# A change to a kernel

A Trainium2 kernel in Tile for eight cores. Each change is traced through the code before it is run; then its result is given, and at the end why.

## The inputs

From the reference program:

~~~python
D_MODEL = 1024
BATCH = 1
SEQ = 256
DEPTH = 2
N_A = DEPTH // 2
N_B = DEPTH - N_A
GLA_HEADS = 4
GLA_KD = D_MODEL // 2
GLA_VD = D_MODEL
GLA_DK = GLA_KD // GLA_HEADS
GLA_DV = GLA_VD // GLA_HEADS
GLA_RANK = 16
GLA_TAU = 16.0
GLA_CHUNK = 64
FOX_HEADS = 16
FOX_HEAD_DIM = 64
FOX_WIDTH = FOX_HEADS * FOX_HEAD_DIM
FOX_BLOCK = 128
D_FF = 2816
PLE_DIM = 256
LN_EPS = 1e-5
DEEPNORM_ALPHA = (2 * DEPTH) ** 0.25
DEEPNORM_BETA = (8 * DEPTH) ** -0.25
kernel_name = "yoco_gla_fox_macaron_deepnorm"
_drawn_inputs = setup_float32
def setup_float32(seed: int = 0) -> dict:
    key = jax.random.key(0)
    ks = jax.random.split(key, 32)
    f32 = jnp.float32
    def nrm(k, shape, fan_in, scale=1.0):
        return jax.random.normal(k, shape, f32) * (scale * fan_in ** -0.5)
    def gain(k, shape):
        return 1.0 + 0.02 * jax.random.normal(k, shape, f32)
    def bias(k, shape):
        return 0.02 * jax.random.normal(k, shape, f32)
    gla_in_width = 2 * GLA_KD + 2 * GLA_VD + GLA_RANK
    return {
        "x": jax.random.normal(ks[0], (BATCH, SEQ, D_MODEL), f32),
        "p": jax.random.normal(ks[1], (DEPTH, BATCH, SEQ, PLE_DIM), f32),
        "ffn1_w_in": nrm(ks[2], (DEPTH, D_MODEL, 2 * D_FF), D_MODEL),
        "ffn1_w_out": nrm(ks[3], (DEPTH, D_FF, D_MODEL), D_FF, DEEPNORM_BETA),
        "ln1_g": gain(ks[4], (DEPTH, D_MODEL)),
        "ln1_b": bias(ks[5], (DEPTH, D_MODEL)),
        "gla_w_in": nrm(ks[6], (N_A, D_MODEL, gla_in_width), D_MODEL),
        "gla_w_a2": nrm(ks[7], (N_A, GLA_RANK, GLA_KD), GLA_RANK),
        "gla_b_a": bias(ks[8], (N_A, GLA_KD)),
        "gla_gn_g": gain(ks[9], (N_A, GLA_VD)),
        "gla_gn_b": bias(ks[10], (N_A, GLA_VD)),
        "gla_w_o": nrm(ks[11], (N_A, GLA_VD, D_MODEL), GLA_VD, DEEPNORM_BETA),
        "fox_w_kvf": nrm(ks[12], (D_MODEL, 2 * FOX_WIDTH + FOX_HEADS), D_MODEL),
        "fox_b_f": 2.0 + 2.0 * jax.random.uniform(ks[13], (FOX_HEADS,), f32),
        "fox_w_in": nrm(ks[14], (N_B, D_MODEL, 2 * FOX_WIDTH), D_MODEL),
        "fox_w_o": nrm(ks[15], (N_B, FOX_WIDTH, D_MODEL), FOX_WIDTH, DEEPNORM_BETA),
        "ln2_g": gain(ks[16], (DEPTH, D_MODEL)),
        "ln2_b": bias(ks[17], (DEPTH, D_MODEL)),
        "ffn2_w_in": nrm(ks[18], (DEPTH, D_MODEL, 2 * D_FF), D_MODEL),
        "ffn2_w_out": nrm(ks[19], (DEPTH, D_FF, D_MODEL), D_FF, DEEPNORM_BETA),
        "ple_w_gate": nrm(ks[20], (DEPTH, D_MODEL, D_MODEL), D_MODEL),
        "ple_w_proj": nrm(ks[21], (DEPTH, PLE_DIM, D_MODEL), PLE_DIM, DEEPNORM_BETA),
        "ln3_g": gain(ks[22], (DEPTH, D_MODEL)),
        "ln3_b": bias(ks[23], (DEPTH, D_MODEL)),
    }
def setup_float32(seed=0):
    import zlib
    import numpy as np
    out = dict(_drawn_inputs(seed))
    spreads = {}
    factors = {'gla_w_a2': 2.913,
     'gla_b_a': 8.0,
     'gla_gn_g': 26.735,
     'gla_gn_b': 27.406,
     'fox_b_f': 30.576}
    for name, (base, spread) in spreads.items():
        noise = np.random.default_rng([zlib.crc32(name.encode()), seed]).standard_normal(out[name].shape)
        drawn = base * np.exp(spread * noise) if base else spread * noise
        out[name] = __import__('jax').numpy.asarray(drawn.astype(out[name].dtype))
    for name, factor in factors.items():
        out[name] = (out[name] * factor).astype(out[name].dtype)
    return out
def setup_inputs():
    return {k: jnp.asarray(v).astype(jnp.bfloat16) for k, v in setup_float32(0).items()}
~~~

## The kernel

This version passes the check below. Parts that the changes do not touch are left out, as marked.

~~~python
import heapq
from concourse import mybir
import concourse.bass as bass
from concourse.masks import make_identity, make_lower_triangular, make_upper_triangular
G = [list(range(8))]
AF = mybir.ActivationFunctionType
OP = mybir.AluOpType
BF = mybir.dt.bfloat16
F32 = mybir.dt.float32
I32 = mybir.dt.int32
CORES = ("core_a", "core_b", "hbm")
ALPHA = 4.0 ** 0.25
EPS = 1e-5
NEG = -1.0e9
OFF = 5.5
SETL, SETS = "natural_log_exp_and_others", "silu_and_others"
# ... lines 17 to 27 left out
class Kernel:
    def __init__(self, tc, ins, outs):
        self.tc, self.nc, self.ins, self.out = tc, tc.nc, ins, outs[0]
    def load(self, eng, out, in_):
        ins = eng.dma_start(out=out, in_=in_)
        lst = self.loads
        if eng is self.nc.sync and self.window and len(lst) >= self.window:
# ... lines 35 to 38 left out
        if eng is self.nc.sync:
# ... lines 40 to 51 left out
    def build(self):
        tc, nc, ins = self.tc, self.nc, self.ins
        self.loads, self.window = [], 8
        with tc.sbuf_pool(name="const", bufs=1) as cp, tc.sbuf_pool(name="work", bufs=2) as wp, \
                tc.psum_pool(name="psum", bufs=1) as pp:
            self.cp, self.wp, self.pp = cp, wp, pp
            T = lambda shape, dt, name: cp.tile(shape, dt, name=name)
# ... lines 59 to 63 left out
            for key in ("10", "20", "11", "21"):
                self.ffw[key] = T([128, 8, 2, 352], BF, f"ffw{key}")
                self.ffo[key] = T([128, 3, 1024], BF, f"ffo{key}")
            self.load_ffn("ffn1", 0, self.ffw["10"], self.ffo["10"])
            nc.scalar.dma_start(out=x_sb[1][:], in_=ins["x"][0, 128:256, :])
            self.lnp = T([128, 3, 2, 2, 8], BF, "lnp")
            for i in range(3):
                for j, c in enumerate("gb"):
                    self.load(nc.sync, self.lnp[:, i, j, :, :], ins[f"ln{i+1}_{c}"].rearrange("l (p k) -> p l k", p=128))
# ... lines 73 to 95 left out
            self.wgate = T([128, 2, 1024], BF, "wgate")
            self.wproj = T([128, 2, 256], BF, "wproj")
            self.p_sb = T([128, 2, 2, 256], BF, "p_sb")
            self.load(nc.sync, self.p_sb[:].rearrange("t l h n -> t (l h) n"), ins["p"].rearrange("l o (h t) n -> t (l o h) n", t=128))
            self.load(nc.sync, self.wproj[:], ins["ple_w_proj"].rearrange("l (p k) n -> p l (k n)", p=128))
            self.load(nc.sync, self.wgate[:, 0], ins["ple_w_gate"][0].rearrange("(p k) n -> p (k n)", p=128))
            self.load_ffn("ffn2", 0, self.ffw["20"], self.ffo["20"])
            fk = ins["fox_w_kvf"].rearrange("(p k) n -> p k n", p=128)
            fi = ins["fox_w_in"][0].rearrange("(p k) n -> p k n", p=128)
            self.fk = T([128, 8, 128], BF, "fk")
            self.fv = T([128, 8, 130], BF, "fv")
            self.fq = T([128, 8, 128], BF, "fq")
            self.fg = T([128, 8, 128], BF, "fg")
            self.fwo = T([128, 1024], BF, "fwo")
            self.bfr = T([128, 2], BF, "bfr")
            self.load(nc.sync, self.fv[:, :, 128:130], fk[:, :, bass.ds(self.pS * 2 + 2048, 2)])
            self.load(nc.sync, self.fv[:, :, 0:128], fk[:, :, bass.ds(self.pS * 128 + 1024, 128)])
            self.load(nc.sync, self.fk[:], fk[:, :, bass.ds(self.pS * 128, 128)])
            self.load(nc.sync, self.bfr[:], ins["fox_b_f"][bass.ds(self.pS * 2, 2)].unsqueeze(0).to_broadcast([128, 2]))
            self.load_ffn("ffn1", 1, self.ffw["11"], self.ffo["11"])
            self.load(nc.sync, self.fq[:], fi[:, :, bass.ds(self.pS * 128, 128)])
            self.load(nc.sync, self.fg[:], fi[:, :, bass.ds(self.pS * 128 + 1024, 128)])
            self.load(nc.sync, self.fwo[:], ins["fox_w_o"][0])
            self.load(nc.sync, self.wgate[:, 1], ins["ple_w_gate"][1].rearrange("(p k) n -> p (k n)", p=128))
            self.load_ffn("ffn2", 1, self.ffw["21"], self.ffo["21"])
            E = mybir.EngineType
            ORD = {E.PE, E.Activation, E.DVE, E.Pool}
            man = tc.manual_schedule(engines=ORD)
            man.__enter__()
            self.pV = nc.vector.partition_id()
            self.pT = nc.tensor.partition_id()
            warm = T([128, 512], BF, "warm")
            nc.vector.memset(warm[:], 0.0)
            self.ident = T([128, 128], BF, "ident")
            make_identity(nc, self.ident[:])
            self.ident2 = T([128, 3, 128], BF, "ident2")
            identf = T([128, 128], F32, "identf")
            nc.vector.tensor_copy(identf[:], self.ident[:])
            hi = float(1.4140625)
            nc.vector.tensor_scalar(self.ident2[:, 0, :], identf[:], hi, None, op0=OP.mult)
            nc.vector.tensor_scalar(self.ident2[:, 1, :], identf[:], ALPHA - hi, None, op0=OP.mult)
            nc.vector.tensor_scalar(self.ident2[:, 2, :], identf[:], 0.5, None, op0=OP.mult)
            self.own = T([128, 2, 128], BF, "own")
            nc.vector.memset(self.own[:], 0.0)
            nc.vector.tensor_copy(self.own[:, bass.ds(self.pV // 4, 1), :], self.ident2[:, 2:3, :])
            self.sel = T([128, 16], BF, "sel")
            self.selw = T([128, 4, 16], F32, "selw")
            iv = identf[:].rearrange("p (j t) -> p j t", t=16)
            nc.vector.tensor_tensor(self.selw[:], iv[:, 0:4, :], iv[:, 4:8, :], op=OP.add)
            nc.vector.tensor_tensor(self.selw[:, 0:2, :], self.selw[:, 0:2, :], self.selw[:, 2:4, :], op=OP.add)
            nc.vector.tensor_tensor(self.sel[:], self.selw[:, 0, :], self.selw[:, 1, :], op=OP.add)
            self.ones = T([128, 128], BF, "ones")
            nc.vector.memset(self.ones[:], 1.0 / 1024.0)
            self.one = T([1, 128], BF, "one")
            nc.vector.memset(self.one[:], 1.0)
            self.eps = T([128, 1], F32, "eps")
            nc.vector.memset(self.eps[:], EPS)
            self.zeros = T([128, 64], BF, "zeros")
            nc.vector.memset(self.zeros[:], 0.0)
            self.tri = T([128, 256], BF, "tri")
            nc.gpsimd.memset(self.tri[:], 1.0)
            nc.gpsimd.affine_select(out=self.tri[:, 0:128], in_=self.tri[:, 0:128], compare_op=OP.is_ge, fill=0.0,
                                    base=0, pattern=[[1, 128]], channel_multiplier=-1)
            self.neg = T([128, 128], BF, "neg")
            nc.gpsimd.memset(self.neg[:], 0.0)
            nc.gpsimd.affine_select(out=self.neg[:], in_=self.neg[:], compare_op=OP.is_ge, fill=NEG,
                                    base=0, pattern=[[-1, 128]], channel_multiplier=1)
            self.rmask = T([128, 128], F32, "rmask")
            nc.gpsimd.memset(self.rmask[:], 1.0)
            nc.gpsimd.memset(self.rmask[:, 0:1], 0.0)
            nc.gpsimd.memset(self.rmask[:, 64:65], 0.0)
            self.jV = (self.pV % 2) * 128
            self.lnf = T([128, 3, 2, 2, 8], F32, "lnf")
            self.gnf = T([128, 2], F32, "gnf")
            self.bff = T([128, 2], F32, "bff")
            self.a2a = [[T([128, 1024], BF, f"a2a{s}_{h}") for h in range(2)] for s in range(6)]
            self.ag = [[T([128, 8, 128], BF, f"ag{s}_{h}") for h in range(2)] for s in range(6)]
            shared = [t[:] for s in range(6) for h in range(2) for t in (self.a2a[s][h], self.ag[s][h])]
            self.kT = T([128, 256], BF, "kT")
            self.vS = [T([128, 128], BF, f"vS{h}") for h in range(2)]
            self.nl = T([128, 2, 2, 2], BF, "nl")
            self.fl = T([128, 2, 2], F32, "fl")
            self.gstate = T([128, 256], BF, "gstate")
            self.wz = T([128, 8, 128], BF, "wz")
            self.stage = [0, 0]
            man.__exit__(None, None, None)
            with tc.collective(replica_groups=G, shared_outs=shared, sems=24) as cc:
# ... lines 183 to 225 stand in the diff
            if k4 == 0:
                nc.vector.tensor_copy(x0[:, 0:4, :], ps[:])
# ... lines 228 to 264 stand in the diff
        def up(ps, j, b, k, start, stop):
            c = slice(b * 128, b * 128 + M[b])
            nc.tensor.matmul(ps[0:M[b], j, :], w[:, k, 0, c], xs(k), start=start, stop=False)
            nc.tensor.matmul(ps[0:M[b], j + 1, :], w[:, k, 1, c], xs(k), start=False, stop=stop)
        def act(ps, j, b):
            m = M[b]
            nc.scalar.activation(sil[b][0:m], ps[0:m, j, :], AF.Silu)
            nc.vector.scalar_tensor_tensor(hT[b][0:m], sil[b][0:m], 0.5, ps[0:m, j + 1, :], op0=OP.mult, op1=OP.mult)
        if first and h == 0:
# ... lines 274 to 385 stand in the diff
        sem = cc.sems[(s * 2 + h) * 2 + 1]
        ev = self.ag[s][h]
        n = cc.remote_dma_broadcast_einops(ev[:], xn[:].rearrange("p t k -> p (t k)"), remote_sem=sem, repeat="R p f -> S p R f")
        cc.wait_inc(sem, n, acquire=[ev[:]])
# ... lines 390 to 396 stand in the diff
        nc.scalar.activation(a[:], src, AF.Abs)
# ... lines 398 to 517 stand in the diff
            lf = self.sb([128, 2, 2], F32, "lf", h)
# ... lines 519 to 540 stand in the diff
            L = Ls[e]
            nc.tensor.matmul(L[:, 0:nk], nl[:, 0, e, 0:1].to_broadcast([128, 128]), self.tri[:, 0:nk], start=True, stop=False)
            nc.tensor.matmul(L[:, 0:nk], nl[:, 0, e, 1:2].to_broadcast([128, 128]), self.tri[:, 0:nk], **kw)
            if h == 1:
# ... lines 545 to 600 stand in the diff
            dst = o[:, :, z * 4:z * 4 + 4].rearrange("t p k -> t k p")
            if z == 0:
                nc.vector.tensor_copy(dst, ps[:])
# ... lines 604 to 609 stand in the diff
~~~

## The check

Each version is built for the chip and then run in the instruction-level simulator with its race detector on. The run must end, and the outputs must be finite and agree with the reference within bounds. A version can fail by a data race, a semaphore race, a deadlock, NaN or inf, wrong values, a read of memory that it has not written, or a refusal by the build. The simulator fills memory that was never written with NaN and refuses most reads of bytes that still belong to an earlier tile. Tile gives a tile its slot at its first write; tiles of one tag take their slots in the order in which the code first writes them, while other ready work may be reordered; a deadlock over slots is found when the kernel is built.

## Change 1, to the kernel above

~~~diff
--- before.py
+++ after.py
@@ -183,43 +183,75 @@
                 self.cc = cc
                 with tc.manual_schedule(engines=ORD):
                     nc.scalar.preload_act_table_set(SETS)
-                    wps = self.ps([128, 512], F32, "warmp", "T")
-                    for i in range(4):
-                        nc.tensor.matmul(wps[:], warm[:, 0:128], warm[:], start=True, stop=True)
+                    self.warm = warm
+                    self.fill(4)
                     self.x0, self.xown, self.xs = [None, None], [None, None], [None, None]
-                    self.merge([self.half(0), self.half(1), self.prep()], [0.0, OFF + 1.9, 6.5])
-    def merge(self, gens, starts):
-        q = [(s, i) for i, s in enumerate(starts)]
-        heapq.heapify(q)
-        while q:
-            t, i = heapq.heappop(q)
+                    self.merge([self.half(0), self.half(1), self.prep(), self.pprep()])
+    def merge(self, gens):
+        self.locks, self.ltime, self.free, self.done = {}, {}, {}, set()
+        nxt = {}
+        for i, g in enumerate(gens):
+            nxt[i] = next(g)
+        while nxt:
+            best = None
+            for i, (eng, dur, ready, acq, pri) in nxt.items():
+                if any((l not in self.done) if l[0] == "@" else self.locks.get(l, i) != i for l in acq):
+                    continue
+                st = max([ready, self.free.get(eng, 0.0)] + [self.ltime.get(l, 0.0) for l in acq])
+                if best is None or (st - pri, i) < best[0]:
+                    best = ((st - pri, i), st, i)
+            assert best is not None, (self.locks, nxt)
+            _, st, i = best
+            eng, dur, ready, acq, pri = nxt[i]
+            if eng == "PE" and "T" not in self.locks and self.free.get("PE", 0.0) > 5.0:
+                gap = st - max(self.free["PE"], self.ltime.get("T", 0.0))
+                if gap > 0.8:
+                    self.fill(min(int((gap - 0.3) / 0.27), 10))
+            for l in acq:
+                if l[0] != "@":
+                    self.locks[l] = i
+            self.free[eng] = st + dur
+            self.cur = i
             try:
-                dt = next(gens[i])
-                heapq.heappush(q, (t + dt, i))
+                nxt[i] = gens[i].send(st + dur)
             except StopIteration:
-                pass
+                del nxt[i]
+    def fill(self, n):
+        ps = self.ps([128, 512], F32, "warmp", "T")
+        for i in range(n):
+            self.nc.tensor.matmul(ps[:], self.warm[:, 0:128], self.warm[:], start=True, stop=True)
+    def seg(self, eng, dur, ready, *acq, pri=0.0):
+        t = yield (eng, dur, ready, acq, pri)
+        return t
+    def rel(self, lock, t):
+        assert self.locks.pop(lock) == self.cur
+        self.ltime[lock] = t
     def prep(self):
         nc = self.nc
-        nc.vector.tensor_scalar(self.lnf[:, :, 0], self.lnp[:, :, 0], 0.375, None, op0=OP.mult)
-        nc.vector.tensor_copy(self.lnf[:, :, 1], self.lnp[:, :, 1])
+        t = yield from self.seg("PE", 0.6, 12.0, "T")
         tp = self.ps([16, 8, 128], BF, "wtp", "T")
         for k in range(8):
             nc.tensor.transpose(tp[:, k, :], self.wa[:, k, :], self.ident[:])
         waT = self.sb([16, 8, 128], BF, "waT", 0)
         nc.vector.tensor_copy(waT[:], tp[:])
         nc.vector.tensor_copy(self.gnf[:], self.gn[:])
-        yield 0.8
+        self.rel("T", t + 0.7)
+        t += 0.9
         for z in range(2):
+            t = yield from self.seg("PE", 0.25, t, "T")
             wp = self.ps([128, 4, 128], F32, "wzp", "T")
             for k in range(4):
                 nc.tensor.matmul(wp[:, k, :], waT[:, z * 4 + k, :], self.wa2[0:16, :], start=True, stop=True)
             nc.scalar.copy(self.wz[:, z * 4:z * 4 + 4, :], wp[:])
-            yield 0.8
+            self.rel("T", t + 0.7)
+        self.done.add("@wz")
     def half(self, h):
         nc, T = self.nc, lambda shape, dt, name: self.cp.tile(shape, dt, name=name)
         x0 = T([128, 8, 128], BF, f"x0T{h}")
         self.x0[h] = x0
+        t = 3.0 if h == 0 else 3.5
         for k4 in range(2):
+            t = yield from self.seg("PE", 0.3, t)
             ps = self.ps([128, 4, 128], BF, "xtp", f"{'XZ'[k4]}{h}")
             for k in range(4):
                 nc.tensor.transpose(ps[:, k, :], self.x_sb[h][:, k4 * 4 + k::8], self.ident[:])
@@ -228,37 +260,39 @@
             else:
                 nc.scalar.copy(x0[:, 4:8, :], ps[:])
         self.xs[h] = lambda k: x0[:, k, :]
-        yield 0.5
+        t += 0.7
         xo = T([128, 16, 8], BF, f"xown{h}")
         nc.vector.tensor_copy(xo[:].rearrange("p t k -> p k t"), x0[:, :, bass.ds(self.pV * 16, 16)])
         self.xown[h] = xo
-        yield from self.ffn(h, "10", first=True)
+        t = yield from self.ffn(h, "10", t, first=True)
         if h == 1:
-            self.nc.scalar.preload_act_table_set(SETL)
-        yield from self.reduce_ln(h, 0, 0, 0)
-        yield from self.gla(h)
+            nc.scalar.preload_act_table_set(SETL)
+        if h == 0:
+            nc.vector.tensor_scalar(self.lnf[:, :, 0], self.lnp[:, :, 0], 0.375, None, op0=OP.mult)
+            nc.vector.tensor_copy(self.lnf[:, :, 1], self.lnp[:, :, 1])
+        t = yield from self.reduce_ln(h, 0, 0, 0, t)
+        t = yield from self.gla(h, t)
         if h == 1:
-            self.nc.scalar.preload_act_table_set(SETS)
-        yield from self.reduce_ln(h, 1, 1, 0)
-        yield from self.ffn(h, "20", ple=0)
-        yield from self.reduce_ln(h, 2, 2, 0)
-        yield from self.ffn(h, "11", kvf=True)
-        yield from self.reduce_ln(h, 3, 0, 1)
-        yield from self.fox(h)
+            nc.scalar.preload_act_table_set(SETS)
+        t = yield from self.reduce_ln(h, 1, 1, 0, t)
+        t = yield from self.ffn(h, "20", t, ple=0)
+        t = yield from self.reduce_ln(h, 2, 2, 0, t)
+        t = yield from self.ffn(h, "11", t, kvf=True)
+        t = yield from self.reduce_ln(h, 3, 0, 1, t)
+        t = yield from self.fox(h, t)
         if h == 1:
-            self.nc.scalar.preload_act_table_set(SETS)
-        yield from self.reduce_ln(h, 4, 1, 1)
-        yield from self.ffn(h, "21", ple=1)
-        yield from self.reduce_ln(h, 5, 2, 1)
-        yield from self.store(h)
+            nc.scalar.preload_act_table_set(SETS)
+        t = yield from self.reduce_ln(h, 4, 1, 1, t)
+        t = yield from self.ffn(h, "21", t, ple=1)
+        t = yield from self.reduce_ln(h, 5, 2, 1, t)
+        yield from self.store(h, t)
     def ps(self, shape, dt, name, tag):
         return self.pp.tile(shape, dt, name=name, tag=tag, bufs=1)
     def sb(self, shape, dt, name, h):
         return self.wp.tile(shape, dt, name=name, tag=name + f"_{h}", bufs=1)
-    def ffn(self, h, key, ple=None, first=False, kvf=False):
+    def ffn(self, h, key, t, ple=None, first=False, kvf=False):
         nc = self.nc
         w, wo, xs = self.ffw[key], self.ffo[key], self.xs[h]
-        sil, hT = [None] * 3, [None] * 3
         M = (128, 128, 96)
         sil = [self.sb([128, 128], F32, f"sil{b}", h) for b in range(3)]
         hT = [self.sb([128, 128], BF, f"hT{b}", h) for b in range(3)]
@@ -274,112 +308,122 @@
             X = self.ps([128, 4, 128], F32, "ffx", f"X{h}")
             Z = self.ps([128, 2, 128], F32, "ffz", f"Z{h}")
             for k in range(8):
+                if k % 2 == 0:
+                    t = yield from self.seg("PE", 0.85, max(t, 3.7 + 1.1 * (k // 2)), pri=1.0)
                 up(Z, 0, 1, k, k == 0, k == 7)
                 for b in ((0, 2) if k < 7 else (2, 0)):
                     up(X, b, b, k, k + b == 0, k == 7 and b == 0)
-                if k % 2:
-                    yield 1.0
             act(Z, 0, 1)
             act(X, 0, 0)
-            yield 0.6
             act(X, 2, 2)
             order = (1, 0, 2)
         else:
             for b in range(3):
-                ps = self.ps([128, 2, 128], F32, "ffx", f"{'XZX'[b]}{h}")
                 for k in range(8):
+                    if k % 4 == 0:
+                        t = yield from self.seg("PE", 0.5, max(t, 7.8 if first else 0))
+                    if k == 0:
+                        ps = self.ps([128, 2, 128], F32, "ffx", f"{'XZX'[b]}{h}")
                     up(ps, 0, b, k, k == 0, k == 7)
                 act(ps, 0, b)
-                yield 0.9
             order = (0, 1, 2)
+        tu = t
         if ple is not None:
-            pl = self.ple(h, ple)
-            yield 0.3
+            t, pl = yield from self.ple(h, ple, t)
         if kvf:
-            self.kvf_f(h)
-        Y = [self.ps([128, 512], F32, f"Y{n}", f"Y{n}") for n in range(2)]
+            t = yield from self.kvf_f(h, t)
         for i, b in enumerate(order):
+            rdy = [max(t, tu - 0.2), max(t, tu), max(t, tu + 0.75)][i]
+            t = yield from self.seg("PE", 0.5, rdy, "Y")
+            if i == 0:
+                Y = [self.ps([128, 512], F32, f"Y{n}", f"Y{n}") for n in range(2)]
             if i == 2 and ple is not None:
                 for n in range(2):
                     nc.tensor.matmul(Y[n][:, bass.ds((self.pT % 4) * 128, 128)], self.own[:, n, :], pl[:], start=False, stop=False)
             for n in range(2):
                 nc.tensor.matmul(Y[n][:], hT[b][0:M[b]], wo[0:M[b], b, n * 512:(n + 1) * 512], start=(i == 0), stop=(i == 2))
-            yield 0.45
         if kvf and h == 1:
             nc.scalar.preload_act_table_set(SETL)
-        yield from self.evac_send(h, Y)
+        t = yield from self.evac_send(h, Y, t)
         if kvf:
-            self.kvf(h)
-    def ple(self, h, l):
+            yield from self.kvf(h, t)
+        return t
+    def ple(self, h, l, t):
         nc = self.nc
         xs = self.xs[h]
-        pT = self.sb([128, 2, 128], BF, "pT", h)
-        tp = self.ps([128, 2, 128], BF, "ptp", "T")
+        t = yield from self.seg("PE", 0.7, t, "T", f"@p{l}{h}")
+        zp = self.ps([128, 2, 128], F32, "zp", "T")
+        for k in range(8):
+            nc.tensor.matmul(zp[:, 0, :], xs(k), self.wgate[:, l, k * 128:(k + 1) * 128], start=(k == 0), stop=False)
         for kb in range(2):
-            nc.tensor.transpose(tp[:, kb, :], self.p_sb[:, l, h, kb::2], self.ident[:])
-        nc.vector.tensor_copy(pT[:], tp[:])
-        zp = self.ps([128, 2, 128], F32, "zp", "T")
-        for k in range(8):
-            nc.tensor.matmul(zp[:, 0, :], xs(k), self.wgate[:, l, k * 128:(k + 1) * 128], start=(k == 0), stop=(k == 7))
-        for kb in range(2):
-            nc.tensor.matmul(zp[:, 1, :], pT[:, kb, :], self.wproj[:, l, kb * 128:(kb + 1) * 128], start=(kb == 0), stop=(kb == 1))
+            nc.tensor.matmul(zp[:, 1, :], self.ptT[l][h][:, kb, :], self.wproj[:, l, kb * 128:(kb + 1) * 128], start=False, stop=(kb == 1))
         th = self.sb([128, 128], F32, "plth", h)
         nc.scalar.activation(th[:], zp[:, 0, :], AF.Tanh, scale=0.5)
         pl = self.sb([128, 128], BF, "pl", h)
         nc.vector.scalar_tensor_tensor(pl[:], th[:], 1.0, zp[:, 1, :], op0=OP.add, op1=OP.mult)
-        return pl
-    def evac_send(self, h, Y):
+        self.rel("T", t + 0.75)
+        return t, pl
+    def evac_send(self, h, Y, t):
         nc, cc = self.nc, self.cc
         s = self.stage[h]
         part = self.sb([128, 1024], BF, f"part", h)
+        t = yield from self.seg("DVE", 0.6, t + 0.05, pri=0.2)
         nc.vector.tensor_copy(part[:, 0:512], Y[0][:])
         nc.scalar.copy(part[:, 512:1024], Y[1][:])
         sem = cc.sems[(s * 2 + h) * 2]
         recv = self.a2a[s][h]
         n = cc.remote_dma_broadcast_einops(recv[:], part[:], remote_sem=sem, rearrange="R (S t) f -> S (R t) f")
         cc.wait_inc(sem, n, acquire=[recv[:]])
-        yield 0.6
-    def reduce_ln(self, h, s, i, l):
+        self.rel("Y", t + 0.1)
+        return t + 0.15 + 1.4
+    def reduce_ln(self, h, s, i, l, t):
         nc, cc = self.nc, self.cc
         recv = self.a2a[s][h]
+        yield from self.seg("PE", 0.15, t - 1.3, "S")
         S = self.ps([128, 160], F32, "lnS", "S")
         xo = self.xown[h][:].rearrange("p t k -> p (t k)")
         nc.tensor.matmul(S[:, 0:128], self.ident2[:, 0, :], xo, start=True, stop=False)
         nc.tensor.matmul(S[:, 0:128], self.ident2[:, 1, :], xo, start=False, stop=False)
-        yield 1.4
+        t = yield from self.seg("PE", 0.2, t, pri=0.25)
         for k in range(8):
             nc.tensor.matmul(S[:, k:128:8], recv[:, k::8], self.sel[:], start=False, stop=(k == 7))
-        yield 0.3
         rr = self.sb([128, 2, 128], BF, "rr", h)
+        t = yield from self.seg("DVE", 0.53, t + 0.15, pri=0.25)
         nc.vector.tensor_copy(rr[:, 0, :], S[:, 0:128])
         nc.vector.tensor_tensor(rr[:, 1, :], S[:, 0:128], rr[:, 0, :], op=OP.mult)
-        yield 0.5
+        t = yield from self.seg("PE", 0.25, t + 0.1, pri=0.25)
         st = S[:, 128:160].rearrange("p (a t) -> p a t", a=2)
         for k in range(8):
             nc.tensor.matmul(st, self.ones[:], rr[:, :, k::8], start=(k == 0), stop=(k == 7))
-        yield 0.4
         bc = lambda a: a.unsqueeze(2).to_broadcast([128, 16, 8])
         bk = lambda a: a.unsqueeze(1).to_broadcast([128, 16, 8])
         q = self.sb([128, 6, 16], F32, "lnq", h)
-        t0, v, y0, t, w, p = (q[:, j, :] for j in range(6))
+        t0, v, y0, w1, w, p = (q[:, j, :] for j in range(6))
         y = self.sb([128, 16], F32, "lny", h)
         d = self.sb([128, 16, 8], F32, "lnd", h)
         dg = self.sb([128, 16, 8], F32, "lndg", h)
         mu = self.sb([128, 16], F32, "lnmu", h)
-        nc.vector.tensor_copy(mu[:], st[:, 0])
-        nc.vector.tensor_tensor(t0, mu[:], mu[:], op=OP.mult)
-        nc.vector.scalar_tensor_tensor(v, st[:, 1], EPS, t0, op0=OP.add, op1=OP.subtract)
-        nc.vector.tensor_tensor(d[:], S[:, 0:128].rearrange("p (t k) -> p t k", k=8), bc(mu[:]), op=OP.subtract)
-        yield 0.5
-        nc.vector.tensor_scalar(y0.bitcast(I32), v.bitcast(I32), -0.5, 1597463007.0, op0=OP.mult, op1=OP.add)
-        nc.vector.tensor_tensor(t, y0, y0, op=OP.mult)
-        nc.vector.tensor_tensor(dg[:], d[:], bk(self.lnf[:, i, 0, l, :]), op=OP.mult)
-        nc.vector.tensor_tensor(w, t, v, op=OP.mult)
-        yield 0.6
-        nc.vector.scalar_tensor_tensor(p, w, -10.0 / 3.0, w, op0=OP.add, op1=OP.mult)
-        nc.vector.scalar_tensor_tensor(y[:], p, 5.0, y0, op0=OP.add, op1=OP.mult)
-        yield 0.4
-        nc.vector.tensor_tensor(d[:], dg[:], bc(y[:]), op=OP.mult)
+        V = nc.vector
+        ops = [
+            (0.09, lambda: V.tensor_copy(mu[:], st[:, 0])),
+            (0.21, lambda: V.tensor_tensor(t0, mu[:], mu[:], op=OP.mult)),
+            (0.21, lambda: V.scalar_tensor_tensor(v, st[:, 1], EPS, t0, op0=OP.add, op1=OP.subtract)),
+            (0.20, lambda: V.tensor_tensor(d[:], S[:, 0:128].rearrange("p (t k) -> p t k", k=8), bc(mu[:]), op=OP.subtract)),
+            (0.09, lambda: V.tensor_scalar(y0.bitcast(I32), v.bitcast(I32), -0.5, 1597463007.0, op0=OP.mult, op1=OP.add)),
+            (0.20, lambda: V.tensor_tensor(w1, y0, y0, op=OP.mult)),
+            (0.20, lambda: V.tensor_tensor(dg[:], d[:], bk(self.lnf[:, i, 0, l, :]), op=OP.mult)),
+            (0.09, lambda: V.tensor_tensor(w, w1, v, op=OP.mult)),
+            (0.21, lambda: V.scalar_tensor_tensor(p, w, -10.0 / 3.0, w, op0=OP.add, op1=OP.mult)),
+            (0.21, lambda: V.scalar_tensor_tensor(y[:], p, 5.0, y0, op0=OP.add, op1=OP.mult)),
+            (0.33, lambda: V.tensor_tensor(d[:], dg[:], bc(y[:]), op=OP.mult)),
+        ]
+        t += 0.12
+        for j, (dt, f) in enumerate(ops):
+            t = yield from self.seg("DVE", dt, t, pri=0.3)
+            f()
+            if j == 3:
+                self.rel("S", t + 0.1)
+        t = yield from self.seg("DVE", 0.33, t, pri=0.3)
         xn = self.cp.tile([128, 16, 8], BF, name=f"xn{s}_{h}")
         nc.vector.tensor_tensor(xn[:], d[:], bk(self.lnf[:, i, 1, l, :]), op=OP.add)
         self.xown[h] = xn
@@ -390,7 +434,7 @@
         evf = ev[:].rearrange("p r f -> p (r f)")
         self.xs[h] = lambda k: evf[:, k::8]
         self.stage[h] = s + 1
-        yield 0.6 + 1.4
+        return t + 1.45
     def softplus_na(self, src, shape, h, name):
         nc = self.nc
         a = self.sb(shape, F32, name + "a", h)
@@ -398,120 +442,139 @@
         nc.scalar.activation(a[:], a[:], AF.Exp, scale=-1.0)
         nc.scalar.activation(a[:], a[:], AF.Ln, bias=1.0)
         return a
-    def gla(self, h):
+    def gla(self, h, t):
         nc, xs = self.nc, self.xs[h]
-        X, Z, TT = f"X{h}", f"Z{h}", "T"
+        X, Z = f"X{h}", f"Z{h}"
+        t = yield from self.seg("PE", 0.55, t, "@wz")
         zr = self.ps([128, 2, 128], F32, "zr", X)
         nc.tensor.matmul(zr[:, 0, :], self.ba[:], self.one[:], start=True, stop=False)
         for k in range(8):
             nc.tensor.matmul(zr[:, 0, :], self.wz[:, k, :], xs(k), start=False, stop=False)
+        t = yield from self.seg("PE", 0.5, t)
         for k in range(8):
             nc.tensor.matmul(zr[:, 1, :], self.gr[:, k, :], xs(k), start=False, stop=(k == 7))
-        yield 0.95
         la = self.sb([128, 2, 128], F32, "la", h)
+        tz = yield from self.seg("ACT", 1.2, t + 0.15)
         a = self.softplus_na(zr[:], [128, 2, 128], h, "gl")
+        t = yield from self.seg("PE", 0.5, t)
         qkv = self.ps([128, 4, 128], F32, "gqk", Z)
         qk, vp = qkv[:, 0:2, :], qkv[:, 2:4, :].rearrange("p a b -> p (a b)")
         for k in range(8):
             nc.tensor.matmul(qk[:, 0, :], self.gq[:, k, :], xs(k), start=(k == 0), stop=False)
+        t = yield from self.seg("PE", 0.5, t)
         for k in range(8):
             nc.tensor.matmul(qk[:, 1, :], self.gk[:, k, :], xs(k), start=False, stop=(k == 7))
-        yield 0.9
+        t = yield from self.seg("PE", 0.9, t)
         for k in range(8):
             nc.tensor.matmul(vp, xs(k), self.gv[:, k, :], start=(k == 0), stop=(k == 7))
+        tv = t
+        t = yield from self.seg("DVE", 0.35, tz + 0.1)
         nc.vector.scalar_tensor_tensor(la[:], zr[:], 0.0, a[:], op0=OP.min, op1=OP.subtract)
-        yield 0.4
+        t = yield from self.seg("DVE", 0.32, t + 0.13)
         c = self.sb([128, 128], F32, "gc", h)
         nc.vector.tensor_tensor_scan(c[:], self.rmask[:], la[:, 0, :], 0.0, op0=OP.mult, op1=OP.add)
         sg = self.sb([128, 128], F32, "gsg", h)
         nc.scalar.activation(sg[:], la[:, 1, :], AF.Exp)
-        yield 0.4
+        te = yield from self.seg("ACT", 0.42, t + 0.15)
         E = [self.sb([128, 128], F32, f"gE{j}", h) for j in range(3)]
         l16 = self.sb([128, 2], F32, "gl16", h)
         nc.vector.tensor_scalar(l16[:], c[:, 63::64], 1.0 / 16, None, op0=OP.mult)
         v = self.sb([128, 256], BF, "gv", h)
-        nc.vector.tensor_copy(v[:], vp)
         nc.scalar.activation(E[0][:], c[:], AF.Exp, scale=1.0 / 16)
         nc.scalar.activation(E[1][:], c[:], AF.Exp, scale=-1.0 / 16)
-        yield 0.45
+        yield from self.seg("DVE", 0.33, tv + 0.1)
+        nc.vector.tensor_copy(v[:], vp)
         nchunk = 2 if h == 0 else 1
         for j in range(nchunk):
             nc.scalar.activation(E[2][:, j * 64:(j + 1) * 64], c[:, j * 64:(j + 1) * 64], AF.Exp, bias=l16[:, j:j + 1], scale=-1.0 / 16)
         qd = self.sb([128, 128], BF, "gqd", h)
         ki = self.sb([128, 128], BF, "gki", h)
         ks = self.sb([128, 128], BF, "gks", h)
+        t = yield from self.seg("DVE", 0.4, te)
         nc.vector.scalar_tensor_tensor(qd[:], qk[:, 0, :], 128.0 ** -0.5, E[0][:], op0=OP.mult, op1=OP.mult)
         nc.vector.tensor_tensor(ki[:], qk[:, 1, :], E[1][:], op=OP.mult)
-        yield 0.4
         W = 64 * nchunk
+        t = yield from self.seg("DVE", 0.2, t + 0.1)
         nc.vector.tensor_tensor(ks[:, 0:W], qk[:, 1, 0:W], E[2][:, 0:W], op=OP.mult)
-        sr = self.sb([128, 2, 128], F32, "gsr", h)
-        nc.vector.tensor_tensor(sr[:, 0, :], zr[:, 1, :], sg[:], op=OP.mult)
-        at = self.ps([128, 128], F32, "gat", TT)
+        t = yield from self.seg("PE", 0.15, t + 0.1, "T", pri=0.2)
+        at = self.ps([128, 128], F32, "gat", "T")
         nc.tensor.matmul(at[64:128, 0:64], self.zeros[:], qd[:, 0:64], start=True, stop=True)
         nc.tensor.matmul(at[0:64, 0:64], ki[:, 0:64], qd[:, 0:64], start=True, stop=True)
         nc.tensor.matmul(at[64:128, 64:128], ki[:, 64:128], qd[:, 64:128], start=True, stop=True)
         nc.tensor.matmul(at[0:64, 64:128], ks[:, 0:64], qd[:, 64:128], start=True, stop=True)
-        yield 0.35
+        t = yield from self.seg("DVE", 0.2, t + 0.1, pri=0.2)
         aT = self.sb([128, 128], BF, "gaT", h)
         nc.vector.tensor_tensor(aT[:], at[:], self.tri[:, 0:128], op=OP.mult)
+        self.rel("T", t + 0.1)
         if h == 1:
             q3 = self.sb([128, 64], BF, "gq3", h)
             nc.vector.tensor_scalar(q3[:], qd[:, 64:128], E[0][:, 63:64], None, op0=OP.mult)
-        nc.vector.tensor_scalar(sr[:, 1, :], sr[:, 0, :], self.gnf[:, 1:2], None, op0=OP.mult)
-        nc.vector.tensor_scalar(sr[:, 0, :], sr[:, 0, :], self.gnf[:, 0:1], None, op0=OP.mult)
-        yield 0.3
+        sr = self.sb([128, 2, 128], F32, "gsr", h)
+        nc.vector.tensor_tensor(sr[:, 0, :], zr[:, 1, :], sg[:], op=OP.mult)
+        t = yield from self.seg("PE", 0.25, t + 0.35 + 0.15 * h, *(["@state"] * h), pri=0.2)
         o = self.ps([128, 256], F32, "go", X)
         nc.tensor.matmul(o[:], aT[:], v[:], start=True, stop=(h == 0))
         if h == 1:
             nc.tensor.matmul(o[0:64, :], qd[:, 0:64], self.gstate[:], start=False, stop=True)
             nc.tensor.matmul(o[64:128, :], q3[:], self.gstate[:], start=False, stop=True)
-        yield 0.35
+        t = yield from self.seg("DVE", 0.33, t + 0.12, pri=0.2)
         bs = self.sb([128, 6], F32, "gbs", h)
         nc.vector.bn_stats(bs[:], o[:])
+        t = yield from self.seg("DVE", 0.08, t + 0.12, pri=0.2)
         mv = self.sb([128, 2], F32, "gmv", h)
         nc.vector.bn_aggr(mv[:], bs[:])
-        yield 0.6
+        t = yield from self.seg("ACT", 0.45, t + 0.12, pri=0.2)
         y = self.sb([128, 1], F32, "gny", h)
         nc.scalar.activation(y[:], mv[:, 1:2], AF.Ln, bias=self.eps[:])
         nc.scalar.activation(y[:], y[:], AF.Exp, scale=-0.5)
-        yield 0.6
+        nc.vector.tensor_scalar(sr[:, 1, :], sr[:, 0, :], self.gnf[:, 1:2], None, op0=OP.mult)
+        nc.vector.tensor_scalar(sr[:, 0, :], sr[:, 0, :], self.gnf[:, 0:1], None, op0=OP.mult)
+        t = yield from self.seg("DVE", 0.33, t + 0.12, pri=0.2)
         on = self.sb([128, 128], BF, "gon", h)
         nc.vector.tensor_scalar(on[:], o[:, bass.ds(self.jV, 128)], mv[:, 0:1], y[:], op0=OP.subtract, op1=OP.mult)
-        yield 0.3
-        tp = self.ps([128, 128], BF, "gtp", TT)
+        t = yield from self.seg("PE", 0.1, t + 0.12, "T", pri=0.2)
+        tp = self.ps([128, 128], BF, "gtp", "T")
         nc.tensor.transpose(tp[:], on[:], self.ident[:])
-        yield 0.2
+        t = yield from self.seg("DVE", 0.53, t + 0.12, pri=0.2)
         t1 = self.sb([128, 128], F32, "gt1", h)
         nc.vector.tensor_tensor(t1[:], tp[:], sr[:, 0, :], op=OP.mult)
         og = self.sb([128, 128], BF, "gog", h)
         nc.vector.tensor_tensor(og[:], t1[:], sr[:, 1, :], op=OP.add)
-        yield 0.55
+        self.rel("T", t)
+        t = yield from self.seg("PE", 0.5, t + 0.1, "Y", pri=0.2)
         Y = [self.ps([128, 512], F32, f"Y{n}", f"Y{n}") for n in range(2)]
         for n in range(2):
             nc.tensor.matmul(Y[n][:], og[:], self.gwo[:, n * 512:(n + 1) * 512], start=True, stop=True)
-        yield 0.45
-        yield from self.evac_send(h, Y)
+        t = yield from self.evac_send(h, Y, t)
         if h == 0:
+            u = yield from self.seg("DVE", 0.25, t - 1.4)
             kst = self.sb([128, 128], BF, "gkst", h)
             nc.vector.tensor_scalar(kst[:, 0:64], ks[:, 0:64], E[0][:, 127:128], None, op0=OP.mult)
             nc.vector.tensor_copy(kst[:, 64:128], ks[:, 64:128])
+            u = yield from self.seg("PE", 0.1, u + 0.1)
             tk = self.ps([128, 128], BF, "gtk", Z)
             nc.tensor.transpose(tk[:], kst[:], self.ident[:])
+            u = yield from self.seg("DVE", 0.15, u + 0.1)
             kT = self.sb([128, 128], BF, "gkT", h)
             nc.vector.tensor_copy(kT[:], tk[:])
+            u = yield from self.seg("PE", 0.12, u + 0.1)
             gs = self.ps([128, 256], F32, "gs", Z)
             nc.tensor.matmul(gs[:], kT[:], v[:], start=True, stop=True)
             nc.vector.tensor_copy(self.gstate[:], gs[:])
-    def kvf_f(self, h):
+            self.done.add("@state")
+        return t
+    def kvf_f(self, h, t):
         nc, xs = self.nc, self.xs[h]
         if h == 0:
             nc.vector.tensor_copy(self.bff[:], self.bfr[:])
+        t = yield from self.seg("PE", 0.25, t, "T")
         fp = self.ps([128, 2], F32, "ffp", "T")
         for k in range(8):
             nc.tensor.matmul(fp[:], xs(k), self.fv[:, k, 128:130], start=(k == 0), stop=(k == 7))
         nc.vector.tensor_tensor(self.fl[:, h, :], fp[:], self.bff[:], op=OP.add)
-    def kvf(self, h):
+        self.rel("T", t + 0.3)
+        return t
+    def kvf(self, h, t):
         nc, xs = self.nc, self.xs[h]
         if h == 1:
             a = self.softplus_na(self.fl[:], [128, 2, 2], h, "fl_")
@@ -519,22 +582,28 @@
             nc.vector.scalar_tensor_tensor(lf[:], self.fl[:], 0.0, a[:], op0=OP.min, op1=OP.subtract)
             nc.vector.tensor_scalar(self.nl[:, :, :, 0], lf[:], -1.0, None, op0=OP.mult)
             nc.vector.scalar_tensor_tensor(self.nl[:, :, :, 1], lf[:], -1.0, self.nl[:, :, :, 0], op0=OP.mult, op1=OP.subtract)
+            self.done.add("@nl")
+        yield from self.seg("PE", 0.5, t - 2.1)
         kv = self.ps([128, 256], F32, "fkv", f"Z{h}")
         for k in range(8):
             nc.tensor.matmul(kv[:, 128:256], xs(k), self.fv[:, k, 0:128], start=(k == 0), stop=False)
+        yield from self.seg("PE", 0.5, t - 1.6)
         for k in range(8):
             nc.tensor.matmul(kv[:, 0:128], self.fk[:, k, :], xs(k), start=False, stop=(k == 7))
         nc.scalar.copy(self.vS[h][:], kv[:, 128:256])
         nc.scalar.copy(self.kT[:, h * 128:(h + 1) * 128], kv[:, 0:128])
-    def fox(self, h):
+    def fox(self, h, t):
         nc, xs = self.nc, self.xs[h]
         nk = 128 * (h + 1)
         nl = self.nl
+        t = yield from self.seg("PE", 0.5, t, "T", "@nl")
         qg = self.ps([128, 2, 128], F32, "fqg", "T")
         for k in range(8):
             nc.tensor.matmul(qg[:, 0, :], self.fq[:, k, :], xs(k), start=(k == 0), stop=(k == 7))
         qT = self.sb([128, 128], BF, "fqT", h)
+        tq = yield from self.seg("DVE", 0.2, t + 0.1)
         nc.vector.tensor_scalar(qT[:], qg[:, 0, :], 0.125, None, op0=OP.mult)
+        t = yield from self.seg("PE", 0.5, t)
         Ls = [self.ps([128, 256], F32, f"fL{e}", f"{'XZ'[e]}{h}") for e in range(2)]
         kw = dict(start=False, stop=False)
         for e in range(2):
@@ -545,56 +614,78 @@
                 for z in range(2):
                     nc.tensor.matmul(L[:, 128:256], nl[:, 1, e, z:z + 1].to_broadcast([128, 128]), self.tri[:, 0:128], **kw)
             nc.tensor.matmul(L[:, nk - 128:nk], self.ident[:], self.neg[:], **kw)
+        t = yield from self.seg("PE", 0.2, max(t, tq + 0.1))
         for e in range(2):
             nc.tensor.matmul(Ls[e][:, 0:nk], qT[e * 64:(e + 1) * 64, :], self.kT[e * 64:(e + 1) * 64, 0:nk], start=False, stop=True)
-        yield 1.3
+        tl = t
+        tg = yield from self.seg("PE", 0.5, t)
         for k in range(8):
             nc.tensor.matmul(qg[:, 1, :], self.fg[:, k, :], xs(k), start=(k == 0), stop=(k == 7))
-        nm = self.sb([128, 2], F32, "fnm", h)
+        nm = [self.sb([128, 1], F32, f"fnm{e}", h) for e in range(2)]
+        t = yield from self.seg("DVE", 0.5, tl + 0.1)
         for e in range(2):
-            nc.vector.tensor_reduce(nm[:, e:e + 1], Ls[e][:, 0:nk], axis=mybir.AxisListType.X, op=OP.max, negate=True)
-        yield 0.4
+            nc.vector.tensor_reduce(nm[e][:], Ls[e][:, 0:nk], axis=mybir.AxisListType.X, op=OP.max, negate=True)
         P = [self.sb([128, 256], BF, f"fP{e}", h) for e in range(2)]
         rs = [self.sb([128, 1], F32, f"frs{e}", h) for e in range(2)]
         rc = [self.sb([128, 1], F32, f"frc{e}", h) for e in range(2)]
         Pn = [self.sb([128, 256], BF, f"fPn{e}", h) for e in range(2)]
+        t = yield from self.seg("ACT", 0.65, t)
         for e in range(2):
-            nc.scalar.activation(P[e][:, 0:nk], Ls[e][:, 0:nk], AF.Exp, bias=nm[:, e:e + 1], accum_out=rs[e][:])
-        yield 0.6
+            nc.scalar.activation(P[e][:, 0:nk], Ls[e][:, 0:nk], AF.Exp, bias=nm[e][:], accum_out=rs[e][:])
+        t = yield from self.seg("DVE", 0.5, t - 0.1)
         for e in range(2):
             nc.vector.reciprocal(rc[e][:], rs[e][:])
             nc.vector.tensor_scalar(Pn[e][:, 0:nk], P[e][:, 0:nk], rc[e][:], None, op0=OP.mult)
-        yield 0.4
+        ta = yield from self.seg("ACT", 0.75, max(tg + 0.1, t - 0.5))
+        a = self.softplus_na(qg[:, 1, :], [128, 128], h, "fg_")
         nb = nk // 128
+        t = yield from self.seg("PE", 0.12 * nb, t + 0.1)
         tp = self.ps([128, 2, nb, 128], BF, "ftp", f"X{h}")
         PT = self.sb([128, 2, nb, 128], BF, "fPT", h)
         for e in range(2):
             for b in range(nb):
                 nc.tensor.transpose(tp[:, e, b, :], Pn[e][:, b * 128:(b + 1) * 128], self.ident[:])
+        t = yield from self.seg("DVE", 0.2 + 0.15 * nb, t + 0.1)
         nc.vector.tensor_copy(PT[:], tp[:])
-        a = self.softplus_na(qg[:, 1, :], [128, 128], h, "fg_")
-        lg = self.sb([128, 128], F32, "flg", h)
-        nc.vector.scalar_tensor_tensor(lg[:], qg[:, 1, :], 0.0, a[:], op0=OP.min, op1=OP.subtract)
-        sg = self.sb([128, 128], F32, "fsg", h)
-        nc.scalar.activation(sg[:], lg[:], AF.Exp)
-        yield 0.6
+        t = yield from self.seg("PE", 0.12 * nb, t + 0.1)
         oT = self.ps([128, 128], F32, "foT", f"Z{h}")
         for e in range(2):
             for b in range(nb):
                 nc.tensor.matmul(oT[e * 64:(e + 1) * 64, :], self.vS[b][:, e * 64:(e + 1) * 64], PT[:, e, b, :], start=(b == 0), stop=(b == nb - 1))
-        yield 0.3
+        tb = yield from self.seg("DVE", 0.2, ta + 0.1)
+        lg = self.sb([128, 128], F32, "flg", h)
+        nc.vector.scalar_tensor_tensor(lg[:], qg[:, 1, :], 0.0, a[:], op0=OP.min, op1=OP.subtract)
+        sg = self.sb([128, 128], F32, "fsg", h)
+        self.rel("T", tb)
+        nc.scalar.activation(sg[:], lg[:], AF.Exp)
+        t = yield from self.seg("DVE", 0.2, max(t + 0.1, tb + 0.4))
         og = self.sb([128, 128], BF, "fog", h)
         nc.vector.tensor_tensor(og[:], sg[:], oT[:], op=OP.mult)
-        yield 0.35
+        t = yield from self.seg("PE", 0.5, t + 0.1, "Y")
         Y = [self.ps([128, 512], F32, f"Y{n}", f"Y{n}") for n in range(2)]
         for n in range(2):
             nc.tensor.matmul(Y[n][:], og[:], self.fwo[:, n * 512:(n + 1) * 512], start=True, stop=True)
-        yield 0.45
-        yield from self.evac_send(h, Y)
-    def store(self, h):
+        t = yield from self.evac_send(h, Y, t)
+        return t
+    def pprep(self):
+        nc = self.nc
+        self.ptT = [[None, None], [None, None]]
+        for l, t in ((0, 21.0), (1, 55.0)):
+            for h in range(2):
+                t = yield from self.seg("PE", 0.12, t, "T")
+                pT = self.cp.tile([128, 2, 128], BF, name=f"ptT{l}{h}")
+                self.ptT[l][h] = pT
+                tp = self.ps([128, 2, 128], BF, "ptp", "T")
+                for kb in range(2):
+                    nc.tensor.transpose(tp[:, kb, :], self.p_sb[:, l, h, kb::2], self.ident[:])
+                nc.vector.tensor_copy(pT[:], tp[:])
+                self.rel("T", t + 0.4)
+                self.done.add(f"@p{l}{h}")
+    def store(self, h, t):
         nc, xs = self.nc, self.xs[h]
         o = self.sb([128, 128, 8], BF, "part", h)
         for z in range(2):
+            t = yield from self.seg("PE", 0.25, t)
             ps = self.ps([128, 4, 128], BF, "stp", f"{'XZ'[z]}{h}")
             for k in range(4):
                 nc.tensor.transpose(ps[:, k, :], xs(z * 4 + k), self.ident[:])
@@ -604,6 +695,5 @@
             else:
                 nc.scalar.copy(dst, ps[:])
         nc.sync.dma_start(out=self.out[0, h * 128:(h + 1) * 128, :], in_=o[:].rearrange("t p k -> t (p k)"))
-        yield 1.0
 def kernel(tc, ins, outs):
     Kernel(tc, ins, outs).build()
~~~

### Trace

1. Hunks in order.
 - Build: the four warm-up matmuls become `self.fill(4)`; `merge` gets four generators and no start times.
 - `merge`, `fill`, `seg`, `rel`: a list scheduler with locks "T", "S", "Y" and flags "@wz", "@state", "@nl", "@p..".
 - `prep`: the `lnf` writes leave it; locks on tag T are added.
 - `half`: times are threaded through; half 0 writes `lnf` before its first `reduce_ln`.
 - `ffn`, `ple`, `evac_send`: Y tiles come after lock "Y"; `pT` is replaced by `ptT`; the `zp` flags change.
 - `reduce_ln`: lock "S"; `t` becomes `w1`; the operations become lambdas.
 - `gla`: the `v` copy, the `sr` operations and the state tail are re-timed.
 - `kvf_f`, `kvf`, `fox`: T lock, "@nl", `fnm` split in two, gate work moved.
 - `pprep`: new; four `ptT` tiles. `store`: a time only.

2. PSUM banks: tags X0, Z0, X1, Z1, T, S, Y0, Y1, each with `bufs=1`, make 8 banks. `warmp` is [128,512] fp32, 2048 bytes, one bank on T. No tag was added.

3. Can a T tile's first write be emitted while an earlier T tile still has readers to be emitted? With the engines in written order, that could be a slot cycle.
 - `prep`: `waT` copy, then `self.rel("T", t + 0.7)`; each `wzp` copy precedes its release.
 - `pprep`: the copy to `pT` precedes the release.
 - `ple`: the Tanh and the `pl` operation both precede it.
 - `gla`: `at` has one reader, `aT`, and `gtp` has one, `t1`; both precede their releases.
 - `kvf_f`: the `fl` add precedes it.
 - `fox`: the readers of `qg` are `qT`, the Abs in `softplus_na` and `lg`; `self.rel("T", tb)` stands after `lg`.
 - `fill` runs only under `"T" not in self.locks`.
 No T reader is emitted after its release.

4. The same question for Y and S. In `ffn` the first of three segments takes "Y" and the next two re-enter, since `self.locks.get(l, i) != i` is false for the owner. Y is allocated at `i == 0`, after the lock; `evac_send` emits both copies, then releases. For S, the readers are `rr` (two operations), `mu`, `v` and `d`. The list has `mu` at j=0, `v` at j=2 and `d` at j=3, and the release comes at j=3 after `f()`. Later operations read only `q`, `d`, `dg` and `y`.

5. X and Z carry no lock. They are private to a half, whose code is sequential.
 - `gla`: `zr` on X is last read by `sr[:, 0, :] = zr[:, 1, :] * sg`, now emitted before `go`.
 - `qkv` on Z is last read by `qd`, `ki`, `ks` and the `v` copy, all before `gtk`; `gkT` is copied before `gs`.
 - `fox`: `Ls` is read by the reductions and the Exps before `ftp` (X) and `foT` (Z).
 - `kvf`: both scalar copies precede `fL1` on Z.
 Each reuse follows its readers.

6. Can `merge` find no candidate, so that `assert best is not None` fires? A T holder has only engine segments before its release: `at` to `aT`, `gtp` to `og`, and `fox` up to `lg`. A Y holder asks only for Y. An S holder asks for nothing. `ple` asks for T and "@p.." together and holds neither while blocked; `fox` does likewise with "@nl". `gla` for h=1 waits for "@state" after releasing T, and half 0 reaches that flag without half 1. Half 0's `fox` waits for "@nl", set by half 1's `kvf`, which needs nothing from that `fox`. No cycle forms. The assertion in `rel` holds because `self.cur = i` is set before each `send`.

7. Fill arithmetic: a gap above 0.8 gives `int((gap - 0.3)/0.27)`, at least `int(0.5/0.27)` = 1, so the tile is written. `self.free["PE"]` exists, since its `get` exceeded 5.0. `warm` was zeroed by memset.

8. Who writes `lnf` before half 1 reads it? Half 0's write is emitted in the same `send` as its first `evac_send`, right where Y is released. Half 0's last `up` segment is ready at 3.7 + 3.3 = 7.0; half 1's six `up` segments of 0.5 start no earlier than 7.8, and half 0 asks for Y right after its own. Half 0 thus takes Y first, and half 1's `reduce_ln` comes after its own Y turn. Ordered.

9. `gnf` and `wz`: `prep` emits both before `self.done.add("@wz")`, and `gla` acquires "@wz" first. `ptT[l][h]` is copied before "@p{l}{h}" is added, which `ple` acquires. `gstate` is copied before "@state". `nl` is written before "@nl".

10. `kvf` for h=1 reads all of `self.fl`, half 0's part included, with no flag for it. Is half 0's `kvf_f` emitted earlier? Half 1 cannot emit its `go` matmul before "@state", which half 0 sets after its own `evac_send`. Half 1 then still has `go`, statistics, Ln/Exp, `on`, transpose, `og`, Y and evacuation, near 4 in model time. Both halves then run the same chain: two `reduce_ln` and one `ffn` before `kvf_f`. Half 0 has no flag to wait for there except `@p00`, prepared first, from 21.0. The lead holds. `kT[:, 0:128]` and `vS[0]` come from half 0's `kvf`, before its third reduction, and are read by half 1's `fox` later.

11. `zp` flags: `zp[:, 0, :]` starts at k=0, clearing the bank's bits; `zp[:, 1, :]` runs with `start=False` on other columns. The Trainium skill's PSUM page says a matmul without the first flag overwrites where the bit is clear, so kb=0 overwrites and kb=1 adds. The former second start would have cleared bits too; the sum is the same.

12. Lambdas in `reduce_ln` capture `mu`, `st`, `t0`, `v`, `d`, `y0`, `w1`, `w`, `p`, `dg`, `y`, `S`, `bc`, `bk`, `V`, `self`, `i`, `l`. The loop binds `j`, `dt`, `f` and `t`, none captured. Renaming `t` to `w1` keeps the time apart from the tile. At j=3 `d` is read from S and `mu`, at j=6 `dg` reads `d`, and at j=10 `d` is overwritten: the old order.

13. `gsr`: slot 0 is written, slot 1 derived from it, then slot 0 scaled; all precede `t1` and `og`. `fnm0` and `fnm1` are [128,1] fp32, valid reduce outputs and biases. Space: four `ptT` of 512 bytes replace two `pT`; growth is small.

14. Could the new PE order stall for ever on `recv`? Every core emits the same order, and each send is emitted before the matmul that reads its result. Semaphores remain `(s * 2 + h) * 2` and that plus 1, and `stage[h]` advances only at the end of `reduce_ln`. Both `kvf` and the state tail use the `xs` captured before that. A wait therefore always follows an earlier send.

15. Weighing: no fault is found. The riskiest access is half 1's read of `fl` (step 10), ordered by model time after "@state"; next is T reuse by `fill`, closed by `"T" not in self.locks`. The forecast is that this version passes.

Verdict before the run: it passes the check (chance of passing: 87 in 100).

### Result

The version passed the check.

## Why change 1 passed

A near version read memory that it had not written, or went out of bounds:

~~~text
concourse.bass_interp.WorkerFailure: Worker process crashed during simulation: 1 (exit code 1), 2 (exit code 1), 3 (exit code 1), 4 (exit code 1), 6 (exit code 1), 7 (exit code 1), 8 (exit code 1)
Worker 1 raised RuntimeError: Attempt to read data for sbuf tensor lnf_255 (id: 49) accessed memory that's uninitialized
(The other workers' errors are in this exception's `raised`, and on stderr.)
~~~

From that version to this one (the hunks that bear on the fault; 11 others are left out):

~~~diff
--- before.py
+++ after.py
@@ -229,6 +230,4 @@
         nc = self.nc
         t = yield from self.seg("PE", 0.6, 12.0, "T")
-        nc.vector.tensor_scalar(self.lnf[:, :, 0], self.lnp[:, :, 0], 0.375, None, op0=OP.mult)
-        nc.vector.tensor_copy(self.lnf[:, :, 1], self.lnp[:, :, 1])
         tp = self.ps([16, 8, 128], BF, "wtp", "T")
         for k in range(8):
@@ -268,4 +268,7 @@
         if h == 1:
             nc.scalar.preload_act_table_set(SETL)
+        if h == 0:
+            nc.vector.tensor_scalar(self.lnf[:, :, 0], self.lnp[:, :, 0], 0.375, None, op0=OP.mult)
+            nc.vector.tensor_copy(self.lnf[:, :, 1], self.lnp[:, :, 1])
         t = yield from self.reduce_ln(h, 0, 0, 0, t)
         t = yield from self.gla(h, t)
~~~

The place most exposed is a name written in one generator and read in another. `merge` sends to whichever unblocked generator has the lowest `st - pri`, so model times decide the order in which code is emitted, and a read emitted before its first write has no writer to wait for.

The near version shows this. There the two `lnf` writes stood in `prep`, behind `self.seg("PE", 0.6, 12.0, "T")`, and nothing printed in `reduce_ln` waits for them. The message reports a read of `lnf_255` as "uninitialized". It names no instruction. The likely reader is half 0's `dg` operation, emitted while `prep` was still losing its turn for the PE.

This version moves the writes into `half`, under `if h == 0:`, directly before `t = yield from self.reduce_ln(h, 0, 0, 0, t)`. Half 0's own read therefore follows by program order, whatever the model times. Half 1 has no flag for `lnf`. It reads later because half 0 takes "Y" first, and the writes fall in the same `send` that releases "Y".

Four other hand-overs between generators gained flags: "@wz", "@state", "@nl", "@p{l}{h}"; `fl`, `bff`, `kT` and `vS` did not. The deciding rule, that a vector-engine read of a tile such as `lnf` needs an earlier emitted write, comes from the message and the code. The pass is a simulator result only.

On a chip. No chip run of this version is shown, and a pass in the simulator leaves that open.

The trace in hindsight. Step 8 decided it: it asked who writes `lnf` before half 1 reads it, and closed this with the write's place and the Y order. Steps 6 and 9 close the flagged producers.

Step 10 is false in "before its third reduction": `kvf` runs inside `ffn(h, "11", ...)`, after calls for stages 0, 1 and 2, so before the fourth, `reduce_ln(h, 3, 0, 1, t)`. Step 14 is false in "Both `kvf` and the state tail use the `xs` captured": the tail reads `ks`, `E[0]` and `v`, and only `kvf` uses `xs`. Step 4 is false in "read only `q`, `d`, `dg` and `y`": the `dg` operation and the final `xn` add also read `lnf`, the very buffer of the near version's message. Step 3 is false in "`fill` runs only under": the build calls `self.fill(4)` before `merge`, without that test, when no T tile is open.

The doubt over `fl` in step 10 rested on model time. The pass settles it for this schedule. No step rested on left-out lines.

To carry over. When a model-time merge of generators decides emission order, check for every buffer written in one generator and read in another that program order, a lock turn or a done flag puts the write first; a start time such as `12.0` does not.
